# A change to a kernel

A Trainium2 kernel in raw Bass. Each change is traced through the code before it is run; then its result is given, and at the end why.

## The inputs

From the reference program:

~~~python
D_MODEL = 1024
BATCH = 1
SEQ = 256
DEPTH = 1
CHUNK = 64
EPS = 1e-6
LRU_WIDTH = D_MODEL
LRU_HEADS = 8
LRU_HEAD_DIM = LRU_WIDTH // LRU_HEADS
LRU_CONV = 4
LRU_C = 8.0
CONV_WIDTH = D_MODEL
CONV_GROUPS = 8
CONV_K = 3
N_BRANCHES = 2
IN_COLS = 2 * LRU_WIDTH + 3 * CONV_WIDTH + N_BRANCHES * D_MODEL
PEER_HEADS = 8
PEER_NKEYS = 128
PEER_N = PEER_NKEYS * PEER_NKEYS
PEER_DKEY = 256
PEER_HALF = PEER_DKEY // 2
PEER_TOPK = 16
PEER_BLOCK = 128
DEPTH_2 = 2
N_MIXERS = 4
ROPE_THETA = 500000.0
Q_BLOCK = 128
LN_EPS = 1e-5
RMS_EPS = 1e-6
MAX_POS_OFFSET = 4096
DIFF_HEADS = 8
DIFF_HEAD_DIM = 64
FOX_HEADS = 16
FOX_HEAD_DIM = 64
MLA_HEADS = 16
MLA_NOPE = 64
MLA_ROPE = 32
MLA_V = 64
MLA_Q_RANK = 384
MLA_KV_RANK = 256
MOBA_HEADS = 16
MOBA_HEAD_DIM = 64
MOBA_BLOCK = 256
MOBA_TOPK = 3
MOBA_Q_CHUNK = 32
PARTIAL_ROT = 64 // 4
D_FF = 2816
CONV_WIDTH_2 = 3
DEEPNORM_ALPHA = (2 * DEPTH_2) ** 0.25
DEEPNORM_BETA = (8 * DEPTH_2) ** -0.25
_drawn_inputs = setup_inputs
def setup_inputs(seed=0):
    out = dict(first_inputs(seed))
    for name, value in second_inputs(seed + 1).items():
        if name != "x":
            out[name + "_2"] = value
    return out
def setup_inputs(seed=0):
    import zlib
    import numpy as np
    out = dict(_drawn_inputs(seed))
    spreads = {}
    factors = {'b_a': 37.703,
     'b_x': 25.341,
     'diff_lambda_q2_2': 8.0,
     'diff_lambda_k2_2': 8.0,
     'diff_subln_g_2': 86.277,
     'ffn_conv_b_2': 8.0,
     'diff_lambda_q1_2': 64.0,
     'diff_lambda_k1_2': 8.0}
    for name, (base, spread) in spreads.items():
        noise = np.random.default_rng([zlib.crc32(name.encode()), seed]).standard_normal(out[name].shape)
        drawn = base * np.exp(spread * noise) if base else spread * noise
        out[name] = __import__('jax').numpy.asarray(drawn.astype(out[name].dtype))
    for name, factor in factors.items():
        out[name] = (out[name] * factor).astype(out[name].dtype)
    return out
~~~

## The kernel

This version passes the check below. Parts that the changes do not touch are left out, as marked.

~~~python
import math
from contextlib import ExitStack
import numpy as np
import concourse.bass as bass
from concourse import mybir
F32 = mybir.dt.float32
F32R = mybir.dt.float32r
I32 = mybir.dt.int32
U32 = mybir.dt.uint32
ALU = mybir.AluOpType
ACT = mybir.ActivationFunctionType
AX = mybir.AxisListType
SEQ, D = 256, 1024
PARTS = 128
TB = SEQ // PARTS
KC = D // PARTS
# ... lines 17 to 19 left out
HEADS, NKEYS, TOPK = 8, 128, 16
# ... lines 21 to 26 left out
GELU_C, GELU_A = math.sqrt(2.0 / math.pi), 0.044715
TWO_PI_PARTS = (6.28125, 0.0019350051879882812, 3.019916050561733e-07)
ROUND = 1.5 * 2.0 ** 23
G1, CA, CAB, BA, BX, LAM, CB, G2, SP4, NSP4, HBA, HBX = 0, 1, 5, 6, 7, 8, 9, 12, 13, 14, 15, 16
# ... lines 31 to 36 stand in the diff
        self.eng, self.sem, self.base, self.n = eng, sem, 0, 0
        self.it, self.per = None, 0
    def enter(self, it, per, rounds_before=0):
        self.it, self.per = it, per
# ... lines 41 to 44 left out
        self.base, self.n, self.it = self.start + rounds * self.per, 0, None
    def step(self, ins):
        ins.then_inc(self.sem, 1)
        self.n += 1
        return ins
    def wait(self):
        if self.it is None:
            self.eng.wait_ge(self.sem, self.base + self.n)
        else:
            self.eng.wait_ge(self.sem, (self.it - self.first) * self.per + (self.base + self.n))
# ... lines 55 to 61 stand in the diff
RING = 4
def start_of(phase):
    count = 0
    for name, n in STREAM:
# ... lines 66 to 69 left out
class Piece:
    def __init__(self, phase, k, it=0, per=0):
        assert per % RING == 0 or isinstance(it, int)
        self.n = (start_of(phase) if phase else 0) + k
        self.it, self.per = it, per
        if isinstance(it, int):
            self.n, self.it, self.per = self.n + it * per, 0, 0
    @property
    def slot(self):
        return self.n % RING
    @property
    def before(self):
        return self.n // RING if isinstance(self.it, int) else self.it * (self.per // RING) + self.n // RING
    @property
    def count(self):
        return self.n // RING + 1 if isinstance(self.it, int) else self.it * (self.per // RING) + (self.n // RING + 1)
    @property
    def loads(self):
        return 16 * self.count if isinstance(self.it, int) else self.it * (16 * self.per // RING) + 16 * (self.n // RING + 1)
    def later(self, k):
        p = Piece(None, 0)
        p.n, p.it, p.per = self.n + k, self.it, self.per
        return p
# ... lines 93 to 99 stand in the diff
    return Piece(f"ffn{l}", 3 * n if n else 1, it, 12)
def piece_out(l, n, it=0):
    return Piece(f"ffn{l}", 3 * n + 4 if n < FF_CHUNKS - 1 else 3 * n + 2, it, 12)
def build(nc, x, w_mix, w_gate, w_out, w_query, keys, u_tab, v_tab, diff_qk, diff_v, diff_out,
          fox_qk, fox_v, fox_f, fox_out, mask_in, ffn_in, ffn_out, consts_in, params_in, ffn_params_in,
          rows_in, subln_in, lambdas_in, forget_bias_in, positions_in, h_saved, out):
    ctx = ExitStack()
    with ctx:
        def sb(name, shape, dt=F32):
            return ctx.enter_context(nc.sbuf_tensor(name, shape, dt))
        def sem(name):
            return ctx.enter_context(nc.semaphore(name))
# ... lines 112 to 115 left out
        xh = sb("xh", [PARTS, KC * SEQ], F32R)
        xl = sb("xl", [PARTS, KC * SEQ], F32R)
        yh = sb("yh", [PARTS, 2 * SEQ], F32R)
        yl = sb("yl", [PARTS, 2 * SEQ], F32R)
# ... lines 120 to 124 left out
        arena = sb("arena", [PARTS, ARENA])
        ps = ctx.enter_context(nc.psum_tensor("ps", [PARTS, 8 * HALF], F32))
        def bank(b, lo=0, n=HALF):
            return ps[:, b * HALF + lo:b * HALF + lo + n]
        def cols(t, p, lo=0, n=D):
            return t[:, p.slot * D + lo:p.slot * D + lo + n]
        def part(lo, n):
            return arena[:, lo:lo + n]
        def at(t, start, n):
# ... lines 134 to 139 stand in the diff
        perm = consts[:, PERM:PERM + PARTS]
        iota = consts[:, IOTA:IOTA + PARTS]
        freq = consts[:, FREQ:FREQ + 1]
# ... lines 143 to 145 left out
        coef = [h_tok[:, SEQ * n:SEQ * n + SEQ] for n in range(2)]
# ... lines 147 to 149 left out
        mask = part(23040, 512)
        ones256 = part(23552, SEQ)
        ones = part(23552, PARTS)
        rope = part(23808, 2 * SEQ)
        h_back = part(24320, TB * D)
# ... lines 155 to 175 left out
        posu = part(7552, 64).bitcast(U32)
        digit = part(7616, 64).bitcast(U32)
        digitf = part(7680, 64)
# ... lines 179 to 184 stand in the diff
        qk = [part(8192 + 512 * n, 512) for n in range(2)]
        qkr = [part(9216 + 512 * n, 512) for n in range(2)]
        rot = part(10240, 512)
# ... lines 188 to 207 left out
        slot_loaded, slot_high, slot_low, slot_done = (
            [sem(f"slot_{what}{s}") for s in range(RING)] for what in ("loaded", "high", "low", "done"))
        x_loaded, consts_loaded, small_loaded = sem("x_loaded"), sem("consts_loaded"), sem("small_loaded")
        keys_loaded, rows_loaded, pos_loaded = sem("keys_loaded"), sem("rows_loaded"), sem("pos_loaded")
        stored, bias_loaded, mask_loaded = sem("stored"), sem("bias_loaded"), sem("mask_loaded")
        h_kept, h_back_loaded = sem("h_kept"), sem("h_back_loaded")
        turned_high, xc_high, merged_high, coef_high = (
            sem(n) for n in ("turned_high", "xc_high", "merged_high", "coef_high"))
        xc_low, merged_low, coef_low = (sem(n) for n in ("xc_low", "merged_low", "coef_low"))
        dve_steps, act_steps = sem("dve_steps"), sem("act_steps")
        pool_ready = sem("pool_ready")
        h_ready, sumsq_ready, var_ready, rstd_ready = (sem(n) for n in ("h_ready", "sumsq_ready", "var_ready", "rstd_ready"))
        normed, turned, xT_ready = sem("normed"), sem("turned"), sem("xT_ready")
        lam_neg, lam_exp, params_ready = sem("lam_neg"), sem("lam_exp"), sem("params_ready")
        pst_ready, xc_ready, vb_ready, cv_done = (sem(n) for n in ("pst_ready", "xc_ready", "vb_ready", "cv_done"))
        bb_used, sq_ready, inner_ready, tg_ready = (sem(n) for n in ("bb_used", "sq_ready", "inner_ready", "tg_ready"))
        ga_used, tm_ready, tm_used, ri_ready = (sem(n) for n in ("ga_used", "tm_ready", "tm_used", "ri_ready"))
        tt_ready, decay_ready, m_ready, root_ready = (sem(n) for n in ("tt_ready", "decay_ready", "m_ready", "root_ready"))
        merged_ready = sem("merged_ready")
        q_ready, score_done, sc_ready, sc_used = (sem(n) for n in ("q_ready", "score_done", "sc_ready", "sc_used"))
        shifted_ready, exp_ready, sel_ready, sel_turned, chosen_ready = (
# ... lines 229 to 234 stand in the diff
        for kind in ("diff", "fox"):
            att_sems.append({n: sem(f"{kind}_{n}") for n in (
                "v_ready", "qk_ready", "rotated", "rope_done", "scores_done", "max_ready", "probs_ready",
                "mixed_ready", "turned", "turned_ready", "pv_done", "osq_ready", "ovar_ready",
                "orstd_ready", "o_ready", "masked")})
        fz_ready, fexp_ready, bias_ready = (sem(n) for n in ("fz_ready", "fexp_ready", "bias_ready"))
        ffn_sems = [{n: sem(f"ffn{l}_{n}") for n in ("conv_ready", "silu_ready", "hid_ready", "hid_high", "hid_low")} for l in range(2)]
        block = ctx.enter_context(nc.Block())
        def rounds(eng, n, body):
            body(0)
            with eng.Fori(1, n) as it:
                body(it)
        def opening(it):
            return isinstance(it, int) and it == 0
        def following(it, e):
            return (it, 1) if e == 0 else (it + 1, 0)
        def all_pairs(eng, body, n=4, chain=None, steps=0, last_steps=0):
            body(0, 0)
            body(0, 1)
            with eng.Fori(1, n - 1) as it:
# ... lines 255 to 257 left out
                body(it, 1)
            if chain:
                chain.leave(n - 2)
# ... lines 261 to 270 stand in the diff
            with eng.Fori(0, 4) as it:
                if chain:
                    chain.enter(it, 4 * steps)
                for n in range(1, 5):
                    step(n, it)
            if chain:
                chain.leave(4)
            for n in range(17, FF_CHUNKS):
                step(n, 0)
        @block.sync
        def _(sp):
            def load(p, src, n=D):
                if not (isinstance(p.before, int) and p.before == 0):
                    sp.wait_ge(slot_low[p.slot], p.before)
                sp.dma_start(cols(raw, p, 0, n), src).then_inc(slot_loaded[p.slot], 16)
            def pick(t, i):
                return t[i] if isinstance(i, int) else t[bass.ds(i, 1)].rearrange("o p n -> (o p) n")
            def mix_round(c):
                for g in range(MIX_GROUPS):
                    load(Piece("mix", g, c, 8), pick(w_mix[g], c))
                load(Piece("mix", 7, c, 8), pick(w_gate, c), 2 * PARTS)
            rounds(sp, KC, mix_round)
# ... lines 293 to 317 stand in the diff
                if kind == "fox":
                    load(Piece("fox_f", 0), fox_f)
                with sp.Fori(0, 4) as it:
                    for n in range(4):
                        load(Piece(f"{kind}_qk", n, it, 4), pick(qk_src, it * 4 + n))
                for k in range(KC):
                    load(Piece(f"{kind}_out", k), out_src[k])
            def ffn_weights(l):
                def step(n, it):
                    if n < FF_CHUNKS - 1:
                        load(piece_gate(l, n + 1, it), pick(ffn_in[l], it * 8 + (2 * n + 2)))
                        load(piece_up(l, n + 1, it), pick(ffn_in[l], it * 8 + (2 * n + 3)))
                    load(piece_out(l, n, it), pick(ffn_out[l], it * 4 + n))
                load(piece_gate(l, 0), ffn_in[l][0])
                load(piece_up(l, 0), ffn_in[l][1])
                ffn_steps(sp, step)
# ... lines 334 to 337 left out
            for b in range(TB):
                sp.wait_ge(normed, 6 * TB + b + 1)
                sp.dma_start(out[:, b, :], h_tok[:, b * D:(b + 1) * D]).then_inc(stored, 16)
            sp.wait_ge(stored, 16 * TB)
        @block.gpsimd
        def _(pool):
# ... lines 344 to 353 left out
            with pool.Fori(0, HEADS) as it:
# ... lines 355 to 358 left out
        def _(a):
# ... lines 360 to 364 left out
            a.dma_start(subln[:, :], subln_in.partition_broadcast(PARTS)).then_inc(small_loaded, 16)
            a.dma_start(lambdas, lambdas_in.partition_broadcast(PARTS)).then_inc(small_loaded, 16)
            def load_rows(first, n):
                for r in range(n):
                    a.dma_start(rows[:, r * D:(r + 1) * D], rows_in[first + r:first + r + 1, :].partition_broadcast(PARTS)
# ... lines 370 to 377 left out
            def take_high(p, n=D):
# ... lines 379 to 381 left out
                a.activation(cols(high, p, 0, n), cols(raw, p, 0, n), ACT.Copy).then_inc(slot_high[p.slot], 1)
# ... lines 383 to 385 left out
            def evacuate_turned(k, gain=None):
                for n in range(4):
                    a.wait_ge(turned, 4 * k + n + 1)
                    if gain is None:
                        ins = a.activation(turned_part(xh, n), bank(n).rearrange("p (c t) -> p c t", c=4), ACT.Copy)
                    else:
                        for i in range(4):
                            c = 4 * (n % 2) + i
                            ins = a.activation(turned_part(xh, n)[:, i], bank(n, i * PARTS, PARTS), ACT.Copy,
# ... lines 395 to 399 left out
            for n in range(RING):
                take_high(Piece("mix", n))
# ... lines 402 to 410 left out
            def mix_round(c):
                later = not isinstance(c, int)
                piece = [Piece("mix", g, c, 8) for g in range(8)]
# ... lines 414 to 418 left out
                a.activation(vb_sb, bank(1, 0, SEQ), ACT.Copy).then_inc(vb_ready, 1)
# ... lines 420 to 422 left out
                a.activation(chunk_of(yh, 0), xc, ACT.Copy).then_inc(xc_high, 1)
# ... lines 424 to 437 left out
                if later:
                    a.wait_ge(merged_ready, c)
# ... lines 440 to 446 left out
            for c in range(KC):
                if c == KC - 1:
                    take_root(KC)
                a.wait_ge(merged_ready, c + 1)
                a.activation(chunk_of(xh, c), part(M_OUT + c * SEQ, SEQ), ACT.Copy).then_inc(merged_high, 1)
            for c in range(KC):
# ... lines 453 to 458 stand in the diff
                    a.wait_ge(slot_done[p.slot], p.count)
                    if it >= 1:
                        a.wait_ge(score_done, it)
                    a.activation(qs[:, q * SEQ:(q + 1) * SEQ], bank(4 + q, 0, SEQ), ACT.Copy).then_inc(q_ready, 1)
                    if 4 * it + q < 15:
                        ahead(p)
                a.wait_ge(score_done, it + 1)
                if it >= 2:
                    a.wait_ge(sc_used, it - 1)
# ... lines 468 to 485 stand in the diff
                if not first:
# ... lines 487 to 504 stand in the diff
            gelu_block(1, first=True)
            take_high(piece_v(0))
            coef_high_part(0, first=True)
# ... lines 508 to 514 stand in the diff
            sum_squares(2, False)
            evacuate_turned(2)
            load_rows(1, 2)
            a.wait_ge(angle_ready, 1)
            a.activation(rope, angles, ACT.Sin).then_inc(rope_ready, 1)
            def attention(kind, s):
                for k in range(KC):
                    ahead(Piece(f"{kind}_v", k))
                for b in range(4):
                    ins = a.activation(v_tok[:, b * HALF:(b + 1) * HALF], bank(b), ACT.Copy)
# ... lines 525 to 529 left out
                def qk_out(it, e):
                    k_piece = Piece(f"{kind}_qk", 2 * e + 1, it, 4)
                    a.wait_ge(slot_done[k_piece.slot], k_piece.count)
                    if not opening(it):
                        a.wait_ge(s["rope_done" if kind == "diff" else "scores_done"], it * 2 + (e - 1))
                    a.activation(qk[e], bank(4), ACT.Copy).then_inc(s["qk_ready"], 1)
                def pair(it, e, last=False):
# ... lines 537 to 547 left out
                    if kind == "diff":
                        a.activation(pT[:, 0:384], bank(6, 0, 384), ACT.Copy).then_inc(s["turned_ready"], 1)
# ... lines 550 to 553 left out
                    else:
                        for m in range(2):
                            ins = a.activation(pT[:, m * 384:m * 384 + 384], bank(5 + m, 0, 384), ACT.Copy)
# ... lines 557 to 563 left out
            def ffn(l):
                s = ffn_sems[l]
                def hidden(n, it=0, first=False):
# ... lines 567 to 574 left out
                    a.activation(chunk_of(yh, n % 2), hid[n % 2], ACT.Copy).then_inc(s["hid_high"], 1)
                def step(n, it):
                    if n + 1 < FF_CHUNKS:
                        hidden(n + 1, it, first=(opening(it) and n == 0))
                    ahead(piece_out(l, n, it))
                hidden(0, first=True)
                ffn_steps(a, step)
# ... lines 582 to 598 left out
        def _(pe):
# ... lines 600 to 608 left out
            def products(dst, left, right, start, stop):
                pe.matmul(dst, left[1], right[0], start=start, stop=False)
                pe.matmul(dst, left[0], right[1], start=False, stop=False)
                return pe.matmul(dst, left[0], right[0], start=False, stop=stop)
            def project_in(p, dst):
                pe.wait_ge(slot_low[p.slot], p.count)
                for k in range(KC):
                    ins = products(dst, (cols(high, p, k * PARTS, PARTS), cols(low, p, k * PARTS, PARTS)),
                                   (chunk_of(xh, k), chunk_of(xl, k)), k == 0, k == KC - 1)
# ... lines 618 to 631 left out
            pe.wait_ge(xT_ready, 4)
            def mix_round(c):
# ... lines 634 to 637 left out
                for g, (dst, free) in enumerate(dsts):
                    if later and free is not None:
                        pe.wait_ge(free, c)
                    project_in(Piece("mix", g, c, 8), dst)
                gate = Piece("mix", 7, c, 8)
# ... lines 643 to 646 left out
                for n in range(2):
                    ins = products(bank(5, n * SEQ, SEQ), (cols(high, gate, n * PARTS, PARTS), cols(low, gate, n * PARTS, PARTS)),
                                   (chunk_of(yh, 0), chunk_of(yl, 0)), True, True)
                ins.then_inc(slot_done[gate.slot], 1)
            rounds(pe, KC, mix_round)
            for k in range(KC):
                pe.wait_ge(merged_low, k + 1)
                project_out(Piece("mix_out", k), xh, xl, k, k == 0, k == KC - 1)
# ... lines 655 to 664 stand in the diff
                for q in range(4):
                    pe.wait_ge(q_ready, 4 * it + q + 1)
                    for t in range(TB):
                        ins = pe.matmul(bank(2 * (it % 2) + t, q * PARTS, PARTS),
# ... lines 669 to 677 stand in the diff
                for t in range(TB):
                    ins = pe.transpose(bank(n // 2, (n % 2) * SEQ + t * PARTS, PARTS),
                                       sel[:, n * SEQ + t * PARTS:n * SEQ + (t + 1) * PARTS], ident)
                if n != 0:
                    ins.then_inc(sel_turned, 1)
            def scatter_round(it):
# ... lines 684 to 690 stand in the diff
                    ins.then_inc(scat_done, 1)
            rounds(pe, SEQ // 16, scatter_round)
            def expert_step(j, it):
# ... lines 694 to 705 stand in the diff
                pe.wait_ge(xT_ready, 4 * k_turn)
                for k in range(KC):
                    project_out(Piece(f"{kind}_v", k), xh, xl, k, k == 0, k == KC - 1)
# ... lines 709 to 715 left out
                def pair(it, e, last=False):
# ... lines 717 to 719 left out
                    if not opening(it):
# ... lines 721 to 725 left out
                    for m in range(2):
                        for t in range(TB):
                            dst = bank(2 * e + m, t * SEQ, SEQ)
                            if kind == "fox":
                                pe.matmul(dst, ones, at(bias_rows, it * 4 * SEQ + (2 * e + m) * SEQ, SEQ),
                                          start=True, stop=False)
                            ins = pe.matmul(dst, src[64 * m:64 * m + 64, t * PARTS:(t + 1) * PARTS],
# ... lines 733 to 738 left out
                    if kind == "diff":
# ... lines 740 to 742 left out
                        for n, (t, k) in enumerate(((0, 0), (1, 0), (1, 1))):
                            ins = pe.transpose(bank(6, n * PARTS, PARTS), att[:, t * SEQ + k * PARTS:t * SEQ + (k + 1) * PARTS], ident)
                        ins.then_inc(s["turned"], 1)
                    else:
                        pe.wait_ge(s["probs_ready"], n1)
                        for m in range(2):
                            for n, (t, k) in enumerate(((0, 0), (1, 0), (1, 1))):
# ... lines 750 to 753 left out
                    if not (opening(it) and e == 0):
                        pe.wait_ge(s["o_ready"], it * 2 + e)
                    if kind == "diff":
                        for t, terms in enumerate((((0, 0),), ((1, 0), (2, 1)))):
                            for n, k in terms:
                                ins = pe.matmul(bank(7, t * PARTS, PARTS), pT[:, n * PARTS:(n + 1) * PARTS],
                                                at(v_tok, it * 2 * PARTS + (k * D + e * PARTS), PARTS),
                                                start=(n < 2), stop=(n != 1))
                    else:
                        for m in range(2):
                            for t, terms in enumerate((((0, 0),), ((1, 0), (2, 1)))):
                                for n, k in terms:
                                    ins = pe.matmul(bank(7, (2 * m + t) * 64, 64), pT[:, m * 384 + n * PARTS:m * 384 + (n + 1) * PARTS],
                                                    at(v_tok, it * 4 * 64 + (k * D + (2 * e + m) * 64), 64),
# ... lines 768 to 776 left out
                pe.wait_ge(xT_ready, 4 * k_turn + 4)
                for k in range(KC):
                    project_out(Piece(f"{kind}_out", k), xh, xl, k, k == 0, k == KC - 1)
            def ffn(l, k_turn):
                s = ffn_sems[l]
                turn(k_turn, h_tok, 3 + 2 * l)
                pe.wait_ge(xT_ready, 4 * k_turn + 4)
# ... lines 784 to 786 left out
                def step(n, it):
                    if n + 1 < FF_CHUNKS:
                        if not (opening(it) and n == 0):
                            pe.wait_ge(s["hid_ready"], it * 4 + n)
                        gate_and_up(n + 1, it)
                    pe.wait_ge(s["hid_low"], it * 4 + (n + 1))
                    project_out(piece_out(l, n, it), chunk_of(yh, n % 2), chunk_of(yl, n % 2), 0,
                                first=(opening(it) and n == 0), last=(n == FF_CHUNKS - 1))
                gate_and_up(0)
                ffn_steps(pe, step)
# ... lines 797 to 802 left out
        def _(v):
# ... lines 804 to 812 left out
            def low_of(dst, src, src_high):
                return v.tensor_tensor(dst, src, src_high.bitcast(F32), ALU.subtract)
            def evacuate_turned(k, gain=None):
                for n in range(4):
                    v.wait_ge(turned_high, 4 * k + n + 1)
                    if gain is None:
                        ins = low_of(turned_part(xl, n), bank(n).rearrange("p (c t) -> p c t", c=4), turned_part(xh, n))
                    else:
                        for i in range(4):
                            c = 4 * (n % 2) + i
                            ins = v.scalar_tensor_tensor(out=turned_part(xl, n)[:, i], in0=bank(n, i * PARTS, PARTS),
                                                         scalar=params[:, c * NP + gain:c * NP + gain + 1],
                                                         in1=turned_part(xh, n)[:, i].bitcast(F32), op0=ALU.mult, op1=ALU.subtract)
                    ins.then_inc(xT_ready, 1)
# ... lines 827 to 837 left out
            def variance(k, b, eps):
                v.wait_ge(sumsq_ready, TB * k + b + 1)
                v.tensor_scalar(var[:, b:b + 1], sumsq[:, b:b + 1], 1.0 / D, eps, ALU.mult, ALU.add).then_inc(var_ready, 1)
# ... lines 841 to 848 left out
            def layer_norm(k, last):
# ... lines 850 to 860 left out
                for b in range(TB):
                    h = tile(h_tok, b)
                    v.wait_ge(rstd_ready, TB * k + b + 1)
                    chain.step(v.tensor_scalar(h, h, negmean[:, b:b + 1], rstd[:, b:b + 1], ALU.add, ALU.mult))
# ... lines 865 to 869 left out
                    v.tensor_tensor(h, h, rows[:, D:], ALU.add).then_inc(normed, 1)
# ... lines 871 to 873 left out
            for n in range(RING):
                take_low(Piece("mix", n))
# ... lines 876 to 884 left out
            v.tensor_reduce(lam2, pairs, AX.X, ALU.add).then_inc(lamdot_ready, 1)
# ... lines 886 to 888 left out
            link(v.tensor_tensor(small[2], small[2], small[1], ALU.add))
# ... lines 890 to 895 left out
            link(v.tensor_scalar(nlam, nlam, -LAMBDA_INIT, None, ALU.add))
            link(v.tensor_scalar(subln[:, :], subln[:, :], 1.0 - LAMBDA_INIT, None, ALU.mult))
            def finish(c, n):
# ... lines 899 to 901 left out
                link(v.tensor_tensor_scan(msq, decay, ix, 0.0, ALU.mult, ALU.add))
                link(v.tensor_tensor(gate_a, gate_a, msq, ALU.mult))
                v.scalar_tensor_tensor(out=at(arena, c, SEQ), in0=gate_a, scalar=0.5, in1=gate_b,
                                       op0=ALU.mult, op1=ALU.add).then_inc(merged_ready, 1)
            def mix_round(c):
# ... lines 907 to 909 left out
                v.tensor_copy(pst, at(params, c * NP, NP)).then_inc(pst_ready, 1)
                v.wait_ge(pst_ready, c + 1)
                piece = [Piece("mix", g, c, 8) for g in range(8)]
                v.wait_ge(slot_done[0], piece[0].count)
                xa = bank(0, 0, SEQ)
                link(v.tensor_scalar(xc, xa, pst[:, CA + 3:CA + 4], pst[:, CAB:CAB + 1], ALU.mult, ALU.add))
                for k in (1, 2, 3):
                    ins = v.scalar_tensor_tensor(out=xc[:, k:], in0=xa[:, :SEQ - k], scalar=pst[:, CA + 3 - k:CA + 4 - k],
                                                 in1=xc[:, k:], op0=ALU.mult, op1=ALU.add)
# ... lines 919 to 924 left out
                low_of(chunk_of(yl, 0), xc, chunk_of(yh, 0)).then_inc(xc_low, 1)
# ... lines 926 to 931 left out
                for k in (1, 2):
                    link(v.scalar_tensor_tensor(out=yb[:, k:], in0=cv[:, :SEQ - k], scalar=pst[:, CB + 2 - k:CB + 3 - k],
                                                in1=yb[:, k:], op0=ALU.mult, op1=ALU.add))
# ... lines 935 to 940 left out
                link(v.tensor_scalar(inner, sq, GELU_A, 1.0, ALU.mult, ALU.add))
# ... lines 942 to 944 left out
                v.scalar_tensor_tensor(out=gg, in0=tg, scalar=1.0, in1=ga, op0=ALU.add, op1=ALU.mult).then_inc(ga_used, 1)
# ... lines 946 to 949 left out
                v.scalar_tensor_tensor(out=gate_a, in0=tm[:, 0:SEQ], scalar=1.0, in1=gg,
                                       op0=ALU.add, op1=ALU.mult)
                v.scalar_tensor_tensor(out=gate_b, in0=tm[:, SEQ:], scalar=1.0, in1=ybb,
                                       op0=ALU.add, op1=ALU.mult).then_inc(tm_used, 1)
                ahead(piece[7])
                v.wait_ge(ri_ready, c + 1)
                v.scalar_tensor_tensor(out=ix, in0=ti, scalar=1.0, in1=xc,
                                       op0=ALU.add, op1=ALU.mult)
                v.wait_ge(tt_ready, c + 1)
                link(v.tensor_scalar(t1, tt, 2.0, 2.0, ALU.mult, ALU.add))
# ... lines 960 to 962 left out
            with v.Fori(1, KC) as it:
# ... lines 964 to 966 left out
            def merged_low_part(c):
                v.wait_ge(merged_high, c + 1)
                low_of(chunk_of(xl, c), part(M_OUT + c * SEQ, SEQ), chunk_of(xh, c)).then_inc(merged_low, 1)
# ... lines 970 to 973 left out
            for c in range(KC):
                ahead(Piece("mix_out", c))
            last = Piece("mix_out", KC - 1)
            v.wait_ge(slot_done[last.slot], last.count)
            for b in range(TB):
                for n in (2 * b, 2 * b + 1):
                    h = h_tok[:, n * HALF:(n + 1) * HALF]
                    ins = v.scalar_tensor_tensor(out=h, in0=bank(n), scalar=0.5, in1=h, op0=ALU.mult, op1=ALU.add)
# ... lines 982 to 987 stand in the diff
                v.wait_ge(sc_ready, it + 1)
                for q in range(4 * it, min(4 * it + 4, 15)):
                    ahead(Piece("query", q))
# ... lines 991 to 1010 left out
                chain.step(ins)
                c4 = cand.rearrange("p (m a b) -> p m a b", m=4, a=16)
                t4 = top1.rearrange("p (m h k) -> p m h k", m=4, h=2)
                v.tensor_tensor(c4, t4[:, :, 0, :].unsqueeze(3).to_broadcast([PARTS, 4, 16, 16]),
                                t4[:, :, 1, :].unsqueeze(2).to_broadcast([PARTS, 4, 16, 16]), ALU.add)
# ... lines 1016 to 1044 left out
                for n, (by, op) in enumerate(((4, ALU.logical_shift_right), (15, ALU.bitwise_and))):
# ... lines 1046 to 1053 left out
                    for b in range(TB):
                        ins = v.tensor_reduce(chosen_of(1 + n)[:, b], e4[:, 2 * b:2 * b + 2], AX.X, ALU.add)
                    chain.step(ins)
            v.wait_ge(exp_ready, 1)
            w3 = sel[:, 0:SEQ].rearrange("p (g k) -> p g k", k=16)
            s16 = expsum[:, 0:16]
            link(v.tensor_reduce(s16, w3, AX.X, ALU.add))
            link(v.reciprocal(s16, s16))
            chain.wait()
            v.tensor_tensor(w3, w3, s16.unsqueeze(2).to_broadcast([PARTS, 16, 16]), ALU.mult).then_inc(sel_ready, 1)
            v.wait_ge(chosen_ready, 2)
# ... lines 1065 to 1070 stand in the diff
                        v.wait_ge(scat_done, it * 4 + (g - 1))
                    v.tensor_tensor(one_hot[g % 2].rearrange("p (t i) -> p t i", t=4),
                                    at(sel_i, it * 16 + 4 * g, 4).unsqueeze(2).to_broadcast([PARTS, 4, PARTS]),
                                    iota4, ALU.is_equal)
                    for u in range(4):
                        ins = v.tensor_scalar(one_hot_w[g % 2][:, u * PARTS:(u + 1) * PARTS], iota,
# ... lines 1077 to 1098 stand in the diff
            coef_low_part(0)
# ... lines 1100 to 1106 stand in the diff
                for n in (2 * b, 2 * b + 1):
                    cs = slice(n * HALF, (n + 1) * HALF)
                    ins = v.tensor_tensor(h_tok[:, cs], h_back[:, cs], bank(n), ALU.add)
                ins.then_inc(h_ready, 1)
# ... lines 1111 to 1119 left out
            v.wait_ge(pos_loaded, 16)
            v.wait_ge(consts_loaded, 16)
            ang, flip = angles[:, SEQ:], angles[:, 0:SEQ]
            link(v.tensor_copy(ang, rope[:, 0:SEQ].bitcast(I32)))
            link(v.tensor_scalar(ang, ang, freq, None, ALU.mult))
            link(v.tensor_scalar(turns, ang, 1.0 / (2.0 * math.pi), ROUND, ALU.mult, ALU.add))
            link(v.tensor_scalar(turns, turns, -ROUND, None, ALU.add))
            for c in TWO_PI_PARTS:
                link(v.scalar_tensor_tensor(out=ang, in0=turns, scalar=-c, in1=ang, op0=ALU.mult, op1=ALU.add))
            link(v.tensor_scalar(ang, ang, 3.1415925, -3.1415925, ALU.min, ALU.max))
            link(v.scalar_tensor_tensor(out=flip, in0=ang, scalar=-1.0, in1=ang, op0=ALU.mult, op1=ALU.max))
            v.tensor_scalar(flip, flip, -1.0, math.pi / 2.0, ALU.mult, ALU.add).then_inc(angle_ready, 1)
            rope2 = [rope[:, n * SEQ:(n + 1) * SEQ].unsqueeze(1).to_broadcast([PARTS, 2, SEQ]) for n in range(2)]
            def attention(kind, s):
                for k in range(KC):
                    ahead(Piece(f"{kind}_v", k))
                if kind == "diff":
                    v.wait_ge(mask_loaded, 16)
                if kind == "fox":
# ... lines 1139 to 1144 left out
                    link(v.tensor_scalar(fz, bank(7, 0, SEQ)[0:16, :], fbias[0:16, :], None, ALU.add))
# ... lines 1146 to 1150 left out
                    link(v.tensor_tensor_scan(c16, ones256[0:16, :], fz, 0.0, ALU.mult, ALU.add))
# ... lines 1152 to 1156 left out
                def rotary(it, e):
                    v.wait_ge(s["rotated"], it * 2 + (e + 1))
                    if not opening(it):
# ... lines 1160 to 1163 left out
                    v.tensor_tensor(qkr[e], qkr[e], rot, ALU.add).then_inc(s["rope_done"], 1)
                def pair(it, e, last=False):
                    n1 = it * 2 + (e + 1)
                    v.wait_ge(s["scores_done"], n1)
                    for m in range(2):
                        ins = v.tensor_tensor(sm[:, m * HALF:(m + 1) * HALF], bank(2 * e + m), mask, ALU.add)
# ... lines 1170 to 1174 left out
                    if kind == "diff":
# ... lines 1176 to 1182 left out
                        for t in range(TB):
                            a_t = att[:, t * SEQ:(t + 1) * SEQ]
                            ins = v.scalar_tensor_tensor(out=a_t, in0=pr[:, HALF + t * SEQ:HALF + (t + 1) * SEQ],
                                                         scalar=rl2[:, t:t + 1], in1=a_t, op0=ALU.mult, op1=ALU.add)
# ... lines 1187 to 1190 left out
                        v.tensor_scalar(ovar, osq, 1.0 / PARTS, EPS_RMS, ALU.mult, ALU.add).then_inc(s["ovar_ready"], 1)
                        v.wait_ge(s["orstd_ready"], n1)
                        for t in range(TB):
                            ins = v.scalar_tensor_tensor(out=at(o_tok, it * 2 * PARTS + (t * D + e * PARTS), PARTS),
# ... lines 1195 to 1197 left out
                    else:
# ... lines 1199 to 1201 left out
                        for m in range(2):
                            for t in range(TB):
                                ins = v.tensor_scalar(at(o_tok, it * 4 * 64 + (t * D + (2 * e + m) * 64), 64),
# ... lines 1205 to 1211 left out
            def ffn(l):
                s = ffn_sems[l]
                def hidden(n, it=0):
# ... lines 1215 to 1217 left out
                    link(v.tensor_copy(p, at(ffn_params, it * 16 + (l * FF_CHUNKS + n) * 4, 4)))
                    v.wait_ge(slot_done[piece_gate(l, n, it).slot], piece_gate(l, n, it).count)
                    link(v.tensor_scalar(conv[e], gate, p[:, 2:3], p[:, 3:4], ALU.mult, ALU.add))
                    for k in (1, 2):
                        ins = v.scalar_tensor_tensor(out=conv[e][:, k:], in0=gate[:, :SEQ - k], scalar=p[:, 2 - k:3 - k],
                                                     in1=conv[e][:, k:], op0=ALU.mult, op1=ALU.add)
# ... lines 1224 to 1232 left out
                    low_of(chunk_of(yl, e), hid[e], chunk_of(yh, e)).then_inc(s["hid_low"], 1)
                def step(n, it):
                    if n + 1 < FF_CHUNKS:
                        hidden(n + 1, it)
                    ahead(piece_out(l, n, it))
# ... lines 1238 to 1280 left out
def kernel(**inputs):
# ... lines 1282 to 1334 left out
    h_saved = nc.dram_tensor("h_saved", (PARTS, TB * D), F32, kind="Internal").ap()
# ... lines 1336 to 1339 left out
~~~

## The check

Each version is built for the chip and then run in the instruction-level simulator with its race detector on. The run must end, and the outputs must be finite and agree with the reference within bounds. A version can fail by a data race, a semaphore race, a deadlock, NaN or inf, wrong values, a read of memory that it has not written, or a refusal by the build. The simulator fills memory that was never written with NaN and refuses most reads of bytes that still belong to an earlier tile.

## Change 1, to the kernel above

~~~diff
--- before.py
+++ after.py
@@ -31,6 +31,9 @@
 NP = 17
 IDENT, PERM, IOTA, FREQ, HSEL = 0, 128, 256, 384, 385
 NCONST = 401
+EARLY_OF_ROUND = (4, 4, 4, 8)
+EARLY = sum(EARLY_OF_ROUND)
+LATE = NKEYS - EARLY
 ARENA = 32768
 class Chain:
     def __init__(self, eng, sem):
@@ -55,7 +58,7 @@
     def link(self, ins):
         self.step(ins)
         self.wait()
-STREAM = [("mix", 8 * KC), ("mix_out", KC), ("query", 16), ("expert", 256),
+STREAM = [("mix", 8 * KC), ("mix_out", KC), ("query", 16), ("expert", NKEYS + LATE),
           ("diff_v", KC), ("diff_qk", 16), ("diff_out", KC), ("ffn0", 3 * FF_CHUNKS),
           ("fox_v", KC), ("fox_f", 1), ("fox_qk", 16), ("fox_out", KC), ("ffn1", 3 * FF_CHUNKS)]
 TOTAL = sum(n for _, n in STREAM)
@@ -93,7 +96,7 @@
 def piece_u(j, it=0):
     return Piece("expert", j if j < 3 else 2 * j - 2, it, 8)
 def piece_v(j, it=0):
-    return Piece("expert", 2 * j + 3 if j < NKEYS - 2 else j + NKEYS, it, 8)
+    return Piece("expert", 2 * j + 3, it, 8) if j < LATE - 3 else Piece("expert", j + LATE, it, 4)
 def piece_gate(l, n, it=0):
     return Piece(f"ffn{l}", 3 * n - 1 if n else 0, it, 12)
 def piece_up(l, n, it=0):
@@ -134,6 +137,12 @@
             return t[:, bass.ds(start, n)]
         def chunk_of(t, k):
             return t[:, k * SEQ:(k + 1) * SEQ]
+        def weights_of(token, j, j_end):
+            return arena[:, :].rearrange("p (j t) -> p j t", t=SEQ)[:, j:j_end, bass.ds(token, 4)].rearrange("p j t -> p t j")
+        def coefficients(j, it):
+            return coef[j % 2] if j < LATE else at(arena, it * (4 * SEQ) + j * SEQ, SEQ)
+        def scattered(g):
+            return bank(g).rearrange("p (t j) -> p t j", t=4)
         def turned_part(t, n):
             return t[:, :].rearrange("p (c t) -> p c t", c=KC)[:, 4 * (n % 2):4 * (n % 2) + 4, n // 2 * PARTS:(n // 2 + 1) * PARTS]
         ident = consts[:, IDENT:IDENT + PARTS]
@@ -179,6 +188,8 @@
         best = part(7744, 64)
         sel = part(7808, 3 * SEQ)
         expsum = part(8576, 32)
+        early_u = [part(9216 + D * n, D) for n in range(4)]
+        xf = part(13312, KC * SEQ)
         v_tok = part(0, TB * D)
         bias_rows = part(2048, 16 * SEQ)
         o_tok = part(6144, TB * D)
@@ -229,6 +240,9 @@
             sem(n) for n in ("shifted_ready", "exp_ready", "sel_ready", "sel_turned", "chosen_ready"))
         one_hots_ready, scat_done, w_written = sem("one_hots_ready"), sem("scat_done"), sem("w_written")
         gelu_ready, coef_ready = sem("gelu_ready"), sem("coef_ready")
+        xf_ready, early_done, early_gelu, early_weighed = (
+            sem(n) for n in ("xf_ready", "early_done", "early_gelu", "early_weighed"))
+        early_loaded = [sem(f"early_loaded{n}") for n in range(4)]
         angle_ready, rope_ready, lamdot_ready, lamexp_ready = (
             sem(n) for n in ("angle_ready", "rope_ready", "lamdot_ready", "lamexp_ready"))
         att_sems = []
@@ -261,10 +275,15 @@
             body(n - 1, 0)
             body(n - 1, 1, last=True)
         def expert_steps(eng, step):
-            with eng.Fori(0, 31) as it:
+            step(0, 0)
+            with eng.Fori(0, (LATE - 4) // 4) as it:
                 for j in range(1, 5):
                     step(j, it)
-            for j in range(NKEYS - 3, NKEYS):
+            step(LATE - 3, 0)
+            with eng.Fori(0, EARLY // 4) as it:
+                for j in range(LATE - 2, LATE + 2):
+                    step(j, it)
+            for j in range(NKEYS - 2, NKEYS):
                 step(j, 0)
         def ffn_steps(eng, step, chain=None, steps=0):
             step(0, 0)
@@ -293,25 +312,34 @@
             sp.dma_start(keysT, keys).then_inc(keys_loaded, 16)
             for k in range(KC):
                 load(Piece("mix_out", k), w_out[k])
-            for q in range(16):
-                if q == 4:
+            p = 0
+            for it, early in enumerate(EARLY_OF_ROUND):
+                for q in range(4 * it, 4 * it + 4):
+                    load(Piece("query", q), w_query[q])
+                if it == 0:
+                    sp.wait_ge(merged_ready, KC)
+                for p in range(p, p + early):
+                    if p >= 4:
+                        sp.wait_ge(early_done, p - 3)
+                    sp.dma_start(early_u[p % 4], u_tab[LATE + p]).then_inc(early_loaded[p % 4], 16)
+                p += 1
+                if it == 0:
                     sp.wait_ge(h_ready, TB)
                     sp.dma_start(h_saved, h_tok[:, :]).then_inc(h_kept, 16)
-                load(Piece("query", q), w_query[q])
             for j in range(3):
                 load(piece_u(j), u_tab[j])
             sp.wait_ge(one_hots_ready, SEQ // 4)
             def expert_step(j, it):
+                if j == NKEYS - 2:
+                    sp.wait_ge(coef_low, LATE)
+                    sp.wait_ge(h_kept, 16)
+                    sp.dma_start(h_back, h_saved).then_inc(h_back_loaded, 16)
+                    sp.dma_start(rope[:, 0:SEQ].bitcast(I32), positions_in.partition_broadcast(PARTS)).then_inc(pos_loaded, 16)
+                    sp.dma_start(mask, mask_in).then_inc(mask_loaded, 16)
                 load(piece_v(j, it), pick(v_tab, it * 4 + j))
-                if j < NKEYS - 3:
+                if j < LATE - 3:
                     load(piece_u(j + 3, it), pick(u_tab, it * 4 + (j + 3)))
-            expert_step(0, 0)
             expert_steps(sp, expert_step)
-            sp.wait_ge(coef_ready, 120)
-            sp.wait_ge(h_kept, 16)
-            sp.dma_start(h_back, h_saved).then_inc(h_back_loaded, 16)
-            sp.dma_start(rope[:, 0:SEQ].bitcast(I32), positions_in.partition_broadcast(PARTS)).then_inc(pos_loaded, 16)
-            sp.dma_start(mask, mask_in).then_inc(mask_loaded, 16)
             def attention_weights(kind, v_src, qk_src, out_src):
                 for k in range(KC):
                     load(Piece(f"{kind}_v", k), v_src[k])
@@ -453,6 +481,7 @@
                 ahead(Piece("mix_out", c))
             sum_squares(1, False)
             evacuate_turned(1, G2)
+            early = 0
             for it in range(4):
                 for q in range(4):
                     p = Piece("query", 4 * it + q)
@@ -468,18 +497,21 @@
                 for b in range(TB):
                     ins = a.activation(sc[it % 2][:, b * HALF:(b + 1) * HALF], bank(2 * (it % 2) + b), ACT.Copy)
                 ins.then_inc(sc_ready, 1)
+                for early in range(early, early + EARLY_OF_ROUND[it]):
+                    a.wait_ge(early_done, early + 1)
+                    a.activation(part((LATE + early) * SEQ, SEQ), bank(4 + early % 4, 0, SEQ), ACT.Gelu_apprx_tanh
+                                 ).then_inc(early_gelu, 1)
+                early += 1
             a.wait_ge(shifted_ready, 1)
             a.activation(sel[:, 0:SEQ], sel[:, 0:SEQ], ACT.Exp).then_inc(exp_ready, 1)
             for b in range(2):
                 a.wait_ge(sel_turned, b + 1)
                 n = (2 - b) * SEQ
                 a.activation(chosen[:, b * HALF:b * HALF + n], bank(b, 0, n), ACT.Copy).then_inc(chosen_ready, 1)
-            w3 = arena[:, :].rearrange("p (j t) -> p j t", t=SEQ)
             with a.Fori(0, SEQ // 16) as it:
                 for g in range(4):
-                    dst = w3[:, :, bass.ds(it * 16 + 4 * g, 4)].rearrange("p j t -> p t j")
                     a.wait_ge(scat_done, it * 4 + (g + 1))
-                    a.activation(dst, bank(g).rearrange("p (t j) -> p t j", t=4), ACT.Copy).then_inc(w_written, 1)
+                    a.activation(weights_of(it * 16 + 4 * g, 0, LATE), scattered(g)[:, :, 0:LATE], ACT.Copy).then_inc(w_written, 1)
             def gelu_block(j, it=0, first=False):
                 p = piece_u(j, it)
                 a.wait_ge(slot_done[p.slot], p.count)
@@ -487,18 +519,19 @@
                     a.wait_ge(coef_low, it * 4 + (j - 1))
                 a.activation(coef[j % 2], bank(4 + j % 4, 0, SEQ), ACT.Gelu_apprx_tanh).then_inc(gelu_ready, 1)
             def coef_high_part(j, it=0, first=False):
-                a.wait_ge(coef_ready, it * 4 + (j + 1))
+                if j < LATE:
+                    a.wait_ge(coef_ready, it * 4 + (j + 1))
                 if not first:
                     p = piece_v(j - 2, it)
                     a.wait_ge(slot_done[p.slot], p.count)
-                a.activation(chunk_of(yh, j % 2), coef[j % 2], ACT.Copy).then_inc(coef_high, 1)
+                a.activation(chunk_of(yh, j % 2), coefficients(j, it), ACT.Copy).then_inc(coef_high, 1)
             def expert_step(j, it):
-                if j + 2 < NKEYS:
+                if j + 2 < LATE:
                     gelu_block(j + 2, it)
                 ahead(piece_v(j, it))
                 if j + 2 < NKEYS:
                     coef_high_part(j + 2, it)
-                if j + 3 < NKEYS:
+                if j + 3 < LATE:
                     ahead(piece_u(j + 3, it))
             a.wait_ge(scat_done, SEQ // 4)
             gelu_block(0, first=True)
@@ -508,7 +541,6 @@
             coef_high_part(1, first=True)
             for j in range(3):
                 ahead(piece_u(j))
-            expert_step(0, 0)
             expert_steps(a, expert_step)
             load_rows(0, 1)
             a.dma_start(fbias[0:16, :], forget_bias_in).then_inc(bias_loaded, 16)
@@ -655,10 +687,11 @@
             turn(1, tmp, 1)
             pe.wait_ge(xT_ready, 8)
             pe.wait_ge(keys_loaded, 16)
+            early = 0
             for it in range(4):
                 for q in range(4):
                     if it >= 1:
-                        pe.wait_ge(q_ready, 4 * (it - 1) + q + 1)
+                        pe.wait_ge(early_gelu, early - 4 + q + 1)
                     project_in(Piece("query", 4 * it + q), bank(4 + q, 0, SEQ))
                 if it >= 2:
                     pe.wait_ge(sc_ready, it - 1)
@@ -669,9 +702,20 @@
                                         qs[:, q * SEQ + t * PARTS:q * SEQ + (t + 1) * PARTS],
                                         keysT[:, (4 * it + q) * PARTS:(4 * it + q + 1) * PARTS], start=True, stop=True)
                 ins.then_inc(score_done, 1)
+                if it == 0:
+                    pe.wait_ge(xf_ready, 1)
+                for early in range(early, early + EARLY_OF_ROUND[it]):
+                    pe.wait_ge(early_loaded[early % 4], 16 * (early // 4 + 1))
+                    if early >= 4:
+                        pe.wait_ge(early_gelu, early - 3)
+                    for k in range(KC):
+                        ins = pe.matmul(bank(4 + early % 4, 0, SEQ), early_u[early % 4][:, k * PARTS:(k + 1) * PARTS],
+                                        chunk_of(xf, k), start=(k == 0), stop=(k == KC - 1))
+                    ins.then_inc(early_done, 1)
+                early += 1
             for j in range(3):
                 if j == 0:
-                    pe.wait_ge(q_ready, 16)
+                    pe.wait_ge(early_gelu, EARLY)
                 project_in(piece_u(j), bank(4 + j, 0, SEQ))
             pe.wait_ge(sel_ready, 1)
             for n in range(3):
@@ -684,7 +728,7 @@
                 for g in range(4):
                     pe.wait_ge(one_hots_ready, it * 4 + (g + 1))
                     if not opening(it):
-                        pe.wait_ge(w_written, it * 4 + (g - 3))
+                        pe.wait_ge(early_weighed, it * 4 + (g - 3))
                     for u in range(4):
                         ins = pe.matmul(bank(g, u * PARTS, PARTS), one_hot[g % 2][:, u * PARTS:(u + 1) * PARTS],
                                         one_hot_w[g % 2][:, u * PARTS:(u + 1) * PARTS], start=True, stop=True)
@@ -694,12 +738,11 @@
                 pe.wait_ge(coef_low, it * 4 + (j + 1))
                 project_out(piece_v(j, it), chunk_of(yh, j % 2), chunk_of(yl, j % 2), 0,
                             first=(opening(it) and j == 0), last=(j == NKEYS - 1))
-                if j + 3 < NKEYS:
+                if j + 3 < LATE:
                     if not (opening(it) and j == 0):
                         pe.wait_ge(gelu_ready, it * 4 + j)
                     project_in(piece_u(j + 3, it), bank(4 + (j + 3) % 4, 0, SEQ))
-            pe.wait_ge(w_written, SEQ // 4)
-            expert_step(0, 0)
+            pe.wait_ge(early_weighed, SEQ // 4)
             expert_steps(pe, expert_step)
             turn(2, h_tok, 2)
             def attention(kind, s, k_turn):
@@ -982,6 +1025,8 @@
                 ins.then_inc(h_ready, 1)
             rms(1)
             evacuate_turned(1, G2)
+            v.wait_ge(xT_ready, 8)
+            v.tensor_tensor(xf, xh[:, :].bitcast(F32), xl[:, :].bitcast(F32), ALU.add).then_inc(xf_ready, 1)
             top4 = top1.rearrange("p (b q k) -> p b q k", b=TB, q=4)
             idx4 = idxf.rearrange("p (b q k) -> p b q k", b=TB, q=4)
             for it in range(4):
@@ -1065,6 +1110,10 @@
             v.wait_ge(h_kept, 16)
             weight, sel_i, sel_j = (chosen[:, n * SEQ:(n + 1) * SEQ] for n in range(3))
             iota4 = iota.unsqueeze(1).to_broadcast([PARTS, 4, PARTS])
+            def weigh_early(n, token, g):
+                v.wait_ge(w_written, n)
+                w = weights_of(token, LATE, NKEYS)
+                v.tensor_tensor(w, w, scattered(g)[:, :, LATE:], ALU.mult).then_inc(early_weighed, 1)
             def one_hot_round(it):
                 for g in range(4):
                     if not (opening(it) and g < 2):
@@ -1077,22 +1126,24 @@
                                               at(sel_j, it * 16 + (4 * g + u), 1), at(weight, it * 16 + (4 * g + u), 1),
                                               ALU.is_equal, ALU.mult)
                     ins.then_inc(one_hots_ready, 1)
+                    if not (opening(it) and g == 0):
+                        weigh_early(it * 4 + g, it * 16 + (4 * g - 4), (g - 1) % 4)
             rounds(v, SEQ // 16, one_hot_round)
+            weigh_early(SEQ // 4, SEQ - 4, 3)
             def weigh(j, it=0):
                 v.wait_ge(gelu_ready, it * 4 + (j + 1))
                 v.tensor_tensor(coef[j % 2], coef[j % 2], at(arena, it * 4 * SEQ + j * SEQ, SEQ), ALU.mult).then_inc(coef_ready, 1)
             def coef_low_part(j, it=0):
                 v.wait_ge(coef_high, it * 4 + (j + 1))
-                low_of(chunk_of(yl, j % 2), coef[j % 2], chunk_of(yh, j % 2)).then_inc(coef_low, 1)
+                low_of(chunk_of(yl, j % 2), coefficients(j, it), chunk_of(yh, j % 2)).then_inc(coef_low, 1)
             def expert_step(j, it):
-                if j + 2 < NKEYS:
+                if j + 2 < LATE:
                     weigh(j + 2, it)
                 ahead(piece_v(j, it))
                 if j + 2 < NKEYS:
                     coef_low_part(j + 2, it)
-                if j + 3 < NKEYS:
+                if j + 3 < LATE:
                     ahead(piece_u(j + 3, it))
-            v.wait_ge(w_written, SEQ // 4)
             weigh(0)
             weigh(1)
             take_low(piece_v(0))
@@ -1100,7 +1151,6 @@
             coef_low_part(1)
             for j in range(3):
                 ahead(piece_u(j))
-            expert_step(0, 0)
             expert_steps(v, expert_step)
             v.wait_ge(h_back_loaded, 16)
             for b in range(TB):
~~~

### Trace

1. The hunks, in order.
- Constants: `EARLY_OF_ROUND` (4,4,4,8), `EARLY` = 20, `LATE` = 108.
- `STREAM`: expert goes from 256 to 236 pieces.
- `piece_v`: 2j+3 for j<105, otherwise j+108 with per 4.
- Helpers `weights_of`, `coefficients`, `scattered`.
- Arena: `early_u` at 9216..13311 and `xf` at 13312..15359.
- Semaphores `xf_ready`, `early_done`, `early_gelu`, `early_weighed`, `early_loaded[4]`.
- `expert_steps`: step 0, 26 trips, step 105, 5 trips, steps 126 and 127.
- Sync queue: early `u_tab` loads between query loads; `h_back`, positions and mask loads move into step 126.
- ACT: early gelus from banks 4..7 into arena 27648 and up; scatter copies only j<108; expert steps rebounded.
- PE: early matmuls into banks 4..7; query, scatter and expert waits changed.
- DVE: `xf` sum, `weigh_early`, `coef_low_part` on `coefficients`.

2. Ring numbering. u(0..2) = 0..2, and u(3..107) = 4,6,..,212. v(0..104) = 3,5,..,211, and v(105..127) = 213..235. That is 108 + 128 = 236 distinct numbers, matching `NKEYS + LATE`, and 236 % 4 = 0. Sync issues v(j) then u(j+3): 3,4,5,..; step 104 gives 211 and 212, step 105 gives 213. The second loop gives 214 + 4it with per 4, a multiple of `RING`. Consistent.

3. Expert loop indices. The first loop covers 1..104, then 105, then 106..125, then 126 and 127. `gelu_block(j + 2)` last runs at step 105 for j = 107. In the second loop `j + 2 < LATE` is 108 < 108, false. `coef_high_part(108..111, it)` waits for `piece_v(106..109, it)`, pieces 214 + 4it and up. `coefficients` reads arena at 27648 + 1024·it onward; the last block, j = 127, ends at 32768. In bounds.

4. Scatter handshake. PE group n = 4it+g waits `early_weighed` ≥ n-3, so group n-4 has left the bank. DVE issues one-hots n, then weighs group n-1 after `w_written` ≥ n. With it = 1, g = 0: n = 4, token 12, bank 3, which is correct. The last call is `weigh_early(64, 252, 3)`. ACT has finished with the bank before DVE reads it, so the two do not collide. Operands are [P,4,20] each, with one PSUM input. Could the early gelu data be unordered with DVE? PE waits `early_gelu` ≥ 20 before `project_in(piece_u(0))`, and the scatter matmuls come later, so `w_written` implies it. PE then waits `early_weighed` ≥ 64 before expert work, which orders the later arena reads through `slot_done`. Closed.

5. Early matmul banks. For it = 0, e = 0..3 write banks 4..7 after PE has waited `q_ready` 1..4. For e = 4..15 PE's `q_ready` waits of the same round free the bank; for e ≥ 16, `early_gelu` ≥ e-3 does. Query round 1 waits `early_gelu` 1..4 (early = 4), round 2 waits 5..8, round 3 waits 9..12. The `for early in range(early, ...)` loop plus `early += 1` leaves 4, 8, 12, 20. Banks are safe.

6. Does the sync queue ever hold a load that an engine needs before it can satisfy that queue's own wait? One new wait is `sp.wait_ge(early_done, p - 3)` for p ≥ 4, sitting before the next round's query loads and, in round 3, before `load(piece_u(j), u_tab[j])`. On ACT, inside the q loop, `q_ready` is followed by `if 4 * it + q < 15: ahead(p)`. The body of `ahead` is left out. Its meaning is fixed by the surroundings: the first `RING` pieces are taken explicitly, `later(k)` exists, and query 15 is excluded while `take_high(piece_v(0))` (expert 3 = query 15 plus 4) is taken by hand. So `ahead(p)` takes the piece four later, and `take_high` reads `raw`, which must be loaded first.

7. Rounds by hand.
- Round 0: ACT `ahead(query 0)` needs query 4. Sync reaches it after early 0..3 (no wait) and `h_ready`. Clear.
- Round 1: ACT needs query 8. Sync must first pass p = 4..7, with `early_done` 1..4. PE produces these in its round 0 after `xf_ready`, with no `early_gelu` wait. Clear.
- Round 2: ACT needs query 12. Sync waits `early_done` 5..8 for p = 8..11. PE produces these in round 1, needing `early_gelu` 1..4, which ACT gave at the end of round 0. Clear.
- Round 3: ACT evacuates query 12 (`q_ready` = 13), then `ahead(query 12)` needs expert piece 0, that is u(0). Sync must first pass p = 12..19: p = 12..15 need `early_done` 9..12, from PE round 2; p = 16 needs `early_done` ≥ 13.

8. Who gives `early_done` 13? It is early index 12, the first of PE's round 3, since rounds 0 to 2 make 12. PE reaches it after the score loop with `pe.wait_ge(q_ready, 4 * it + q + 1)` for q = 0..3, so it needs `q_ready` 16. ACT has given only 13 and stands in `ahead(query 12)` waiting for `slot_loaded[0]` of u(0). Sync stands at `sp.wait_ge(early_done, 13)` before that load. The cycle is ACT on sync, sync on PE, PE on ACT.

9. Could queue depth or reordering open it? The Trainium skill (GPSIMD/PSUM pages on engine queues) describes ScalarE's queue as strict FIFO, so query 13's evacuation cannot pass the blocked take. Sync's program order holds the u(0) load behind its wait. No other line loads slot 0 with that piece. In the code before the change, the u loads followed the query loads with no wait on PE's round. The cycle holds on every schedule.

10. Remaining places. The `early_u` loads wait for `merged_ready` ≥ `KC`, but M_OUT and the tile offsets of the query phase are left out, so overlap with 9216..15359 cannot be decided. Moving the `h_back` load behind `coef_low` ≥ 108 fits: late weights below 27648 are consumed by then, and `h_back` ends at 26368.

11. Weighing. Numbering, banks and scatter ordering close. The certain fault is the eight-expert fourth round: the fifth early load waits on work behind `q_ready` 16, while u(0) sits behind it in the sync queue. The run should stop in query round 3, before the scatter. A race in the unseen arena layout is only possible. The forecast is a deadlock.

Verdict before the run: it deadlocks (chance of passing: 5 in 100).

### Result

The version deadlocked.

~~~text
DeadlockException: Deadlock detected!
simulate(): machine quiescent with 32 timeline(s) still parked — deadlock:
  Core 0: ACT waits for SP, SP waits for PE, PE waits for ACT.
  The program has branches, so an instruction said to be still to come may never run.
  Core 0: ACT is stuck at I-1199 (EventSemaphore, just before kernel.py:410): slot_loaded0 (Sem100) is 352 and must be >= 368. SP I-212 (DMACopy, kernel.py:304) wou
~~~

## Trying a fix

Steps 7 and 8 found this cycle. The required 368 on `slot_loaded0` is 16·23: stream piece 88, `piece_u(0)`; 352 is query 12. The SP line is cut. The three u loads must precede early load 16's wait; the other rounds need no such move.

~~~diff
--- before.py
+++ after.py
@@ -317,4 +317,7 @@
                 for q in range(4 * it, 4 * it + 4):
                     load(Piece("query", q), w_query[q])
+                if it == 3:
+                    for j in range(3):
+                        load(piece_u(j), u_tab[j])
                 if it == 0:
                     sp.wait_ge(merged_ready, KC)
@@ -327,6 +330,4 @@
                     sp.wait_ge(h_ready, TB)
                     sp.dma_start(h_saved, h_tok[:, :]).then_inc(h_kept, 16)
-            for j in range(3):
-                load(piece_u(j), u_tab[j])
             sp.wait_ge(one_hots_ready, SEQ // 4)
             def expert_step(j, it):
~~~

The u loads need only the low parts of queries 12 to 14, which DVE likely takes in round 2, before anything from SP's round 3 is needed. ACT can then finish `q_ready` 16, PE can give `early_done` 13, and loads 16 to 19 follow. Ring order is unchanged. The risk is a fault behind the deadlock: the left-out arena layout around `early_u` and `xf`, or a race in the scatter or expert phase, none of which has run yet. Chance of passing: 80 in 100.

The patched version passed the check.

The pass confirms that ACT can finish the round-3 query takes, and that no later fault shows in the check; the patched version was not run on a chip. This is a cure: the three u loads leave the cycle, and the early experts stay as changed. Early loads 12 to 15 now also queue behind the u loads, though only 16 to 19 had to. The forecast's account of `ahead` rests on left-out lines, and so does the try's account of when DVE takes the low parts. The try says that these are taken before anything from SP's round 3 is needed; that is false, since the loads of queries 12 to 14 stand in that round. They stand ahead of the u loads with no `early_done` wait between, so the patch holds. Nor had none of the risks run: the `xf` sum and the first `early_u` loads had already run when the version stopped.

## Why change 1 failed

The rule comes from the code: a load queue meets its waits in order, so a wait must not stand before a load that its own satisfaction needs. Before the change the u loads followed the query loads directly, with no wait on PE's round-3 scores between them. The Trainium skill's page on debugging hangs names unsatisfiable waits as a cause, so a chip would hang too (not run).

The trace in hindsight. In step 7 the "(no wait)" at early 0..3 holds of `early_done` only: `sp.wait_ge(merged_ready, KC)` stands before those loads, as step 10 says, and `merged_ready` is complete before the query phase, so the forecast does not change. Steps 7 and 8 decided the case, and they hold. Step 9 names two pages for ScalarE's strict FIFO; the PSUM page states it. Step 6 inferred the body of `ahead` from its surroundings; the message supports that reading, since ACT is the engine parked on `slot_loaded0`. Step 10 left the overlap of `early_u` and `xf` undecided because the layout lines are left out; the patched version keeps those placements and the check raised nothing there. The race that step 11 called only possible did not show either.

To carry over. When loads with a new wait are inserted into a shared load queue, list the loads behind that wait and check that the engine meeting it does not depend on any of them, including the take-ahead of a later phase's pieces and the round whose count exceeds the number of buffers.
